# Placement of the early norm-statistics matmuls around the last output tile, and the row split of the first down projection

A Trainium2 kernel in raw Bass, reviewed for correctness before it was run.

## The reference

~~~python
import jax, jax.numpy as jnp
from jax import lax
import numpy as np
import math
D_MODEL = 1024
BATCH = 1
SEQ = 512
DEPTH = 1
CTX_LEN = 256
GRID_W = 64
RET_W = D_MODEL // 2
RET_HEADS = 4
RET_HEAD_DIM = RET_W // RET_HEADS
FOURIER_W = D_MODEL - RET_W
FOURIER_GROUPS = 4
FOURIER_GROUP_DIM = FOURIER_W // FOURIER_GROUPS
MIX_W = RET_W + FOURIER_W
IN_W = 4 * RET_W + FOURIER_W
D_FF = ((8 * D_MODEL // 3 + 127) // 128) * 128
CONV_WIDTH = 3
CHUNK = 128
ROPE_BASE = 10000.0
NORM_EPS = 1e-6
N_MOD = 6
def rms_norm(x, g):
    xf = x.astype(jnp.float32)
    xf = xf * lax.rsqrt(jnp.mean(xf * xf, axis=-1, keepdims=True) + NORM_EPS)
    return xf.astype(x.dtype) * g
def modulate(h, shift, scale):
    return h * (1 + scale) + shift
def adaln(cond, w, b):
    return jnp.split(jax.nn.silu(cond) @ w + b, N_MOD, axis=-1)
def split_heads(t):
    bsz, length, _ = t.shape
    return t.reshape(bsz, length, RET_HEADS, RET_HEAD_DIM).transpose(0, 2, 1, 3).astype(jnp.float32)
def axial_rope(length):
    t = jnp.arange(length)
    row = (t // GRID_W).astype(jnp.float32)
    col = (t % GRID_W).astype(jnp.float32)
    n_freq = RET_HEAD_DIM // 4
    freqs = ROPE_BASE ** (-jnp.arange(n_freq, dtype=jnp.float32) / n_freq)
    ang = jnp.concatenate([row[:, None] * freqs, col[:, None] * freqs], axis=-1)
    return jnp.cos(ang), jnp.sin(ang)
def apply_rope(t, cos, sin):
    half = RET_HEAD_DIM // 2
    t1, t2 = t[..., :half], t[..., half:]
    return jnp.concatenate([t1 * cos - t2 * sin, t1 * sin + t2 * cos], axis=-1)
def retention_scan(q, k, v, log_gamma, init_state, strict):
    bsz, heads, length, dk = q.shape
    dv = v.shape[-1]
    n_chunks = length // CHUNK
    pos = jnp.arange(CHUNK, dtype=jnp.float32)
    diff = pos[:, None] - pos[None, :]
    mask = diff > 0 if strict else diff >= 0
    dmask = jnp.where(mask[None], jnp.exp(jnp.where(mask, diff, 0.0)[None] * log_gamma[:, None, None]), 0.0)
    qc = q.reshape(bsz, heads, n_chunks, CHUNK, dk)
    kc = k.reshape(bsz, heads, n_chunks, CHUNK, dk)
    vc = v.reshape(bsz, heads, n_chunks, CHUNK, dv)
    scores = jnp.einsum('bhncd,bhnmd->bhncm', qc, kc) * dmask[:, None]
    intra = jnp.einsum('bhncm,bhnme->bhnce', scores, vc)
    zeta = jnp.exp((CHUNK - 1 - pos)[None, :] * log_gamma[:, None])
    xi = jnp.exp((pos + 1)[None, :] * log_gamma[:, None])
    kv = jnp.einsum('bhnmd,bhnme->nbhde', kc * zeta[None, :, None, :, None], vc)
    chunk_decay = jnp.exp(CHUNK * log_gamma)[None, :, None, None]
    def step(state, kv_i):
        return state * chunk_decay + kv_i, state
    _, prev = lax.scan(step, init_state, kv)
    cross = jnp.einsum('bhncd,nbhde->bhnce', qc * xi[None, :, None, :, None], prev)
    return (intra + cross).reshape(bsz, heads, length, dv)
def context_states(h_ctx, w_in, lg_f, lg_b):
    kv = h_ctx @ w_in[:, RET_W:3 * RET_W]
    k, v = jnp.split(kv, 2, axis=-1)
    k = split_heads(k) * RET_HEAD_DIM ** -0.5
    v = split_heads(v)
    length = k.shape[2]
    m = jnp.arange(length, dtype=jnp.float32)
    w_f = jnp.exp((length - 1 - m)[None, :] * lg_f[:, None])
    w_b = jnp.exp(m[None, :] * lg_b[:, None])
    s_f = jnp.einsum('bhld,hl,bhle->bhde', k, w_f, v)
    s_b = jnp.einsum('bhld,hl,bhle->bhde', k, w_b, v)
    return s_f, s_b
def fourier_mix(f):
    bsz, length, _ = f.shape
    fg = f.reshape(bsz, length, FOURIER_GROUPS, FOURIER_GROUP_DIM).astype(jnp.float32)
    out = jnp.fft.fft2(fg, axes=(1, 3), norm="ortho").real
    return out.reshape(bsz, length, FOURIER_W).astype(f.dtype)
def token_mixer(h, w_in, w_out, lg_f, lg_b, init_f, init_b, rope):
    proj = h @ w_in
    q, k, v, g, f = jnp.split(proj, [RET_W, 2 * RET_W, 3 * RET_W, 4 * RET_W], axis=-1)
    q = split_heads(q)
    k = split_heads(k) * RET_HEAD_DIM ** -0.5
    v = split_heads(v)
    if rope is not None:
        q = apply_rope(q, *rope)
        k = apply_rope(k, *rope)
    o_f = retention_scan(q, k, v, lg_f, init_f, strict=False)
    flip = lambda t: jnp.flip(t, axis=2)
    o_b = flip(retention_scan(flip(q), flip(k), flip(v), lg_b, init_b, strict=True))
    o = o_f + o_b
    o = o * lax.rsqrt(jnp.mean(o * o, axis=-1, keepdims=True) + NORM_EPS)
    bsz, length = h.shape[0], h.shape[1]
    o = o.transpose(0, 2, 1, 3).reshape(bsz, length, RET_W).astype(h.dtype)
    ret = o * jax.nn.silu(g)
    return jnp.concatenate([ret, fourier_mix(f)], axis=-1) @ w_out
def conv_ffn(h, w_up, conv_w, conv_b, w_down, rows):
    bsz, length, _ = h.shape
    u = (h @ w_up).reshape(bsz, rows, length // rows, 2 * D_FF)
    up = jnp.pad(u, ((0, 0), (0, 0), (1, 1), (0, 0)))
    u = up[:, :, :-2] * conv_w[0] + up[:, :, 1:-1] * conv_w[1] + up[:, :, 2:] * conv_w[2] + conv_b
    a, b = jnp.split(u.reshape(bsz, length, 2 * D_FF), 2, axis=-1)
    return (jax.nn.silu(a) * b) @ w_down
def first_inputs(seed: int = 0) -> dict:
    key = jax.random.key(seed)
    ks = jax.random.split(key, 20)
    nrm = lambda k, shape, s: jax.random.normal(k, shape, jnp.float32) * s
    base = 1.0 - 2.0 ** (-5.0 - jnp.arange(RET_HEADS, dtype=jnp.float32))
    logit = jnp.log(base / (1.0 - base))
    return {
        "x": nrm(ks[0], (BATCH, SEQ, D_MODEL), 1.0),
        "c": nrm(ks[1], (BATCH, D_MODEL), 1.0),
        "ctx": nrm(ks[2], (BATCH, CTX_LEN, D_MODEL), 1.0),
        "c_ctx": nrm(ks[3], (D_MODEL,), 1.0),
        "w_ada": nrm(ks[4], (DEPTH, D_MODEL, N_MOD * D_MODEL), D_MODEL ** -0.5),
        "b_ada": nrm(ks[5], (DEPTH, N_MOD * D_MODEL), 0.02),
        "g_mix_pre": 1.0 + nrm(ks[6], (DEPTH, D_MODEL), 0.05),
        "g_mix_post": 1.0 + nrm(ks[7], (DEPTH, D_MODEL), 0.05),
        "g_ffn_pre": 1.0 + nrm(ks[8], (DEPTH, D_MODEL), 0.05),
        "g_ffn_post": 1.0 + nrm(ks[9], (DEPTH, D_MODEL), 0.05),
        "w_in": nrm(ks[10], (DEPTH, D_MODEL, IN_W), D_MODEL ** -0.5),
        "ret_decay_fwd": logit[None] + nrm(ks[11], (DEPTH, RET_HEADS), 0.1),
        "ret_decay_bwd": logit[None] + nrm(ks[12], (DEPTH, RET_HEADS), 0.1),
        "w_out": nrm(ks[13], (DEPTH, MIX_W, D_MODEL), MIX_W ** -0.5),
        "w_up": nrm(ks[14], (DEPTH, D_MODEL, 2 * D_FF), D_MODEL ** -0.5),
        "conv_w": nrm(ks[15], (DEPTH, CONV_WIDTH, 2 * D_FF), CONV_WIDTH ** -0.5),
        "conv_b": nrm(ks[16], (DEPTH, 2 * D_FF), 0.02),
        "w_down": nrm(ks[17], (DEPTH, D_FF, D_MODEL), D_FF ** -0.5),
    }
def first_block(x, c, ctx, c_ctx, w_ada, b_ada, g_mix_pre, g_mix_post, g_ffn_pre, g_ffn_post,
              w_in, ret_decay_fwd, ret_decay_bwd, w_out, w_up, conv_w, conv_b, w_down):
    seq_len = x.shape[1]
    rows = seq_len // GRID_W
    rope = axial_rope(seq_len)
    ctx_s = ctx
    for layer in range(DEPTH):
        lg_f = jax.nn.log_sigmoid(ret_decay_fwd[layer].astype(jnp.float32))
        lg_b = jax.nn.log_sigmoid(ret_decay_bwd[layer].astype(jnp.float32))
        sh_a, sc_a, gt_a, sh_f, sc_f, gt_f = [m[:, None, :] for m in adaln(c, w_ada[layer], b_ada[layer])]
        csh_a, csc_a, cgt_a, csh_f, csc_f, cgt_f = adaln(c_ctx, w_ada[layer], b_ada[layer])
        h_ctx = modulate(rms_norm(ctx_s, g_mix_pre[layer]), csh_a, csc_a)
        s_f, s_b = context_states(h_ctx, w_in[layer], lg_f, lg_b)
        h_lat = modulate(rms_norm(x, g_mix_pre[layer]), sh_a, sc_a)
        mix = token_mixer(h_lat, w_in[layer], w_out[layer], lg_f, lg_b, s_f, s_b, rope)
        x = x + gt_a * rms_norm(mix, g_mix_post[layer])
        h_ffn = modulate(rms_norm(x, g_ffn_pre[layer]), sh_f, sc_f)
        ffn = conv_ffn(h_ffn, w_up[layer], conv_w[layer], conv_b[layer], w_down[layer], rows)
        x = x + gt_f * rms_norm(ffn, g_ffn_post[layer])
        if layer + 1 < DEPTH:
            zero = jnp.zeros_like(s_f)
            mix_c = token_mixer(h_ctx, w_in[layer], w_out[layer], lg_f, lg_b, zero, zero, None)
            ctx_s = ctx_s + cgt_a * rms_norm(mix_c, g_mix_post[layer])
            h_cffn = modulate(rms_norm(ctx_s, g_ffn_pre[layer]), csh_f, csc_f)
            ffn_c = conv_ffn(h_cffn, w_up[layer], conv_w[layer], conv_b[layer], w_down[layer], 1)
            ctx_s = ctx_s + cgt_f * rms_norm(ffn_c, g_ffn_post[layer])
    return x
CONV_WIDTH_2 = D_MODEL // 2
CONV_KERNEL = 31
N_HEADS = 8
HEAD_DIM = 64
ATT_WIDTH = N_HEADS * HEAD_DIM
N_BRANCH = 2
D_FF_2 = -(-8 * D_MODEL // (3 * 256)) * 256
IN_COLS = 2 * CONV_WIDTH_2 + 3 * ATT_WIDTH + N_BRANCH * D_MODEL
Q_BLOCK = 128
EPS = 1e-6
def rmsnorm(x, g):
    xf = x.astype(jnp.float32)
    y = xf * lax.rsqrt(jnp.mean(xf * xf, axis=-1, keepdims=True) + EPS)
    return (y * g.astype(jnp.float32)).astype(x.dtype)
def layernorm(x, g, b):
    xf = x.astype(jnp.float32)
    mu = jnp.mean(xf, axis=-1, keepdims=True)
    xc = xf - mu
    y = xc * lax.rsqrt(jnp.mean(xc * xc, axis=-1, keepdims=True) + EPS)
    return (y * g.astype(jnp.float32) + b.astype(jnp.float32)).astype(x.dtype)
def causal_depthwise_conv(u, w, b):
    ch = u.shape[-1]
    y = lax.conv_general_dilated(
        u, w[:, None, :].astype(u.dtype), window_strides=(1,), padding=[(CONV_KERNEL - 1, 0)],
        dimension_numbers=("NWC", "WIO", "NWC"), feature_group_count=ch)
    return y + b
def stick_breaking_attention(q, k, v):
    s_len = q.shape[1]
    scale = 1.0 / math.sqrt(q.shape[-1])
    qf = q.astype(jnp.float32) * scale
    kf = k.astype(jnp.float32)
    vf = v.astype(jnp.float32)
    outs = []
    for start in range(0, s_len, Q_BLOCK):
        end = start + Q_BLOCK
        z = jnp.einsum("bqhd,bkhd->bhqk", qf[:, start:end], kf[:, :end])
        t_idx = start + jnp.arange(Q_BLOCK)[:, None]
        s_idx = jnp.arange(end)[None, :]
        causal = s_idx < t_idx
        log_keep = jnp.where(causal, jax.nn.log_sigmoid(-z), 0.0)
        log_after = lax.cumsum(log_keep, axis=3, reverse=True) - log_keep
        a = jnp.where(causal, jnp.exp(jax.nn.log_sigmoid(z) + log_after), 0.0)
        outs.append(jnp.einsum("bhqk,bkhd->bqhd", a, vf[:, :end]))
    return jnp.concatenate(outs, axis=1).astype(q.dtype)
def hybrid_mixer(h, w_in, conv_w, conv_b, conv_ln_g, conv_ln_b, w_conv_out, w_att_out, w_o):
    b, s, _ = h.shape
    proj = h @ w_in
    glu_in, qkv, gates = jnp.split(proj, [2 * CONV_WIDTH_2, 2 * CONV_WIDTH_2 + 3 * ATT_WIDTH], axis=-1)
    u_val, u_gate = jnp.split(glu_in, 2, axis=-1)
    u = u_val * jax.nn.sigmoid(u_gate)
    u = causal_depthwise_conv(u, conv_w, conv_b)
    u = jax.nn.silu(layernorm(u, conv_ln_g, conv_ln_b))
    y_conv = u @ w_conv_out
    qkv = qkv.reshape(b, s, 3, N_HEADS, HEAD_DIM)
    o = stick_breaking_attention(qkv[:, :, 0], qkv[:, :, 1], qkv[:, :, 2])
    y_att = o.reshape(b, s, ATT_WIDTH) @ w_att_out
    g_conv, g_att = jnp.split(gates, 2, axis=-1)
    merged = jax.nn.sigmoid(g_conv) * y_conv + jax.nn.sigmoid(g_att) * y_att
    return merged @ w_o
def swiglu_ffn(h, w_ffn_in, w_ffn_out):
    gate, up = jnp.split(h @ w_ffn_in, 2, axis=-1)
    return (jax.nn.silu(gate) * up) @ w_ffn_out
def _normal(k, shape, scale):
    return jax.random.normal(k, shape, jnp.float32) * scale
def second_inputs(seed: int = 0) -> dict:
    key = jax.random.key(seed)
    ks = jax.random.split(key, 20)
    D = D_MODEL
    return {
        "x": _normal(ks[0], (BATCH, SEQ, D), 1.0),
        "c": _normal(ks[1], (BATCH, D), 1.0),
        "ada_w": _normal(ks[2], (DEPTH, D, 6 * D), D ** -0.5),
        "ada_b": _normal(ks[3], (DEPTH, 6 * D), 0.02),
        "pre_mix_g": 1.0 + _normal(ks[4], (DEPTH, D), 0.02),
        "post_mix_g": 1.0 + _normal(ks[5], (DEPTH, D), 0.02),
        "pre_ffn_g": 1.0 + _normal(ks[6], (DEPTH, D), 0.02),
        "post_ffn_g": 1.0 + _normal(ks[7], (DEPTH, D), 0.02),
        "w_in": _normal(ks[8], (DEPTH, D, IN_COLS), D ** -0.5),
        "conv_w": _normal(ks[9], (DEPTH, CONV_KERNEL, CONV_WIDTH_2), CONV_KERNEL ** -0.5),
        "conv_b": _normal(ks[10], (DEPTH, CONV_WIDTH_2), 0.02),
        "conv_ln_g": 1.0 + _normal(ks[11], (DEPTH, CONV_WIDTH_2), 0.02),
        "conv_ln_b": _normal(ks[12], (DEPTH, CONV_WIDTH_2), 0.02),
        "w_conv_out": _normal(ks[13], (DEPTH, CONV_WIDTH_2, D), CONV_WIDTH_2 ** -0.5),
        "w_att_out": _normal(ks[14], (DEPTH, ATT_WIDTH, D), ATT_WIDTH ** -0.5),
        "w_o": _normal(ks[15], (DEPTH, D, D), D ** -0.5),
        "w_ffn_in": _normal(ks[16], (DEPTH, D, 2 * D_FF_2), D ** -0.5),
        "w_ffn_out": _normal(ks[17], (DEPTH, D_FF_2, D), D_FF_2 ** -0.5),
    }
def second_block(x, c, ada_w, ada_b, pre_mix_g, post_mix_g, pre_ffn_g, post_ffn_g, w_in, conv_w, conv_b,
              conv_ln_g, conv_ln_b, w_conv_out, w_att_out, w_o, w_ffn_in, w_ffn_out):
    c_act = jax.nn.silu(c)
    for l in range(DEPTH):
        mod = c_act @ ada_w[l] + ada_b[l]
        sh1, sc1, ga1, sh2, sc2, ga2 = [m[:, None, :] for m in jnp.split(mod, 6, axis=-1)]
        h = rmsnorm(x, pre_mix_g[l]) * (1.0 + sc1) + sh1
        y = hybrid_mixer(h, w_in[l], conv_w[l], conv_b[l], conv_ln_g[l], conv_ln_b[l],
                         w_conv_out[l], w_att_out[l], w_o[l])
        x = x + ga1 * rmsnorm(y, post_mix_g[l])
        h = rmsnorm(x, pre_ffn_g[l]) * (1.0 + sc2) + sh2
        y = swiglu_ffn(h, w_ffn_in[l], w_ffn_out[l])
        x = x + ga2 * rmsnorm(y, post_ffn_g[l])
    return x
def setup_inputs(seed=0):
    out = dict(first_inputs(seed))
    for name, value in second_inputs(seed + 1).items():
        if name != "x":
            out[name + "_2"] = value
    return out
def reference(
    x, c, ctx, c_ctx, w_ada, b_ada, g_mix_pre, g_mix_post, g_ffn_pre, g_ffn_post, w_in,
    ret_decay_fwd, ret_decay_bwd, w_out, w_up, conv_w, conv_b, w_down, c_2, ada_w_2, ada_b_2,
    pre_mix_g_2, post_mix_g_2, pre_ffn_g_2, post_ffn_g_2, w_in_2, conv_w_2, conv_b_2,
    conv_ln_g_2, conv_ln_b_2, w_conv_out_2, w_att_out_2, w_o_2, w_ffn_in_2, w_ffn_out_2,
):
    x = first_block(
        x, c, ctx, c_ctx, w_ada, b_ada, g_mix_pre, g_mix_post, g_ffn_pre, g_ffn_post, w_in,
        ret_decay_fwd, ret_decay_bwd, w_out, w_up, conv_w, conv_b, w_down,
    )
    return second_block(
        x, c_2, ada_w_2, ada_b_2, pre_mix_g_2, post_mix_g_2, pre_ffn_g_2, post_ffn_g_2, w_in_2,
        conv_w_2, conv_b_2, conv_ln_g_2, conv_ln_b_2, w_conv_out_2, w_att_out_2, w_o_2,
        w_ffn_in_2, w_ffn_out_2,
    )
_drawn_inputs = setup_inputs
def setup_inputs(seed=0):
    import zlib
    import numpy as np
    out = dict(_drawn_inputs(seed))
    spreads = {}
    factors = {'conv_b': 5.012,
     'pre_mix_g_2': 5.974,
     'post_mix_g_2': 6.766,
     'pre_ffn_g_2': 16.84,
     'post_ffn_g_2': 29.122,
     'conv_b_2': 8.0,
     'conv_ln_g_2': 29.369,
     'conv_ln_b_2': 28.141}
    for name, (base, spread) in spreads.items():
        noise = np.random.default_rng([zlib.crc32(name.encode()), seed]).standard_normal(out[name].shape)
        drawn = base * np.exp(spread * noise) if base else spread * noise
        out[name] = __import__('jax').numpy.asarray(drawn.astype(out[name].dtype))
    for name, factor in factors.items():
        out[name] = (out[name] * factor).astype(out[name].dtype)
    return out
~~~

## The kernel before

This version passed the check below.

Parts that the change does not touch are left out, as marked.

~~~python
from contextlib import ExitStack
import numpy as np
import concourse.bass as bass
from concourse import mybir
P = 128
D, L, LC = 1024, 512, 256
KT = D // P
TT, TC = L // P, LC // P
HEADS, HD = 4, 128
RET = HEADS * HD
GROUPS = 4
FF = ((8 * D // 3 + 127) // 128) * 128
FT = FF // P
ROW = 64
NH2, HD2 = 8, 64
CW = 512
CT = CW // P
TAPS = 31
EPS = 1e-6
CH = 2048
NEG = -1e30
C_Q, C_KV, C_F, C_DFT, C_G = 0, 2, 6, 9, (8, 10)
C_OUT = 11
C_UP = 15
C_DOWN = C_UP + FT
C_U = C_DOWN + 12
C_K2, C_V2, C_Q2, C_GATES = C_U + 4, C_U + 6, C_U + 8, C_U + 10
C_MERGE = C_GATES + 8
C_O = C_MERGE + 4
C_UP2 = C_O + 4
C_DOWN2 = C_UP2 + FT
N_CHUNKS = C_DOWN2 + FT // 2
ADA_FIRST = 8
ADA_W = 1024
ADA_GROUPS = 10
STEPS_UP = 24
STEPS_DOWN = STEPS_UP + FT + 12
STEPS = KT * ADA_GROUPS
VECS = [("c", KT), ("cc", KT), ("c2", KT), ("b_ada", 48), ("b_ada2", 48), ("g0", KT), ("p0", KT), ("g1", KT),
        ("p1", KT), ("g2", KT), ("p2", KT), ("g3", KT), ("p3", KT), ("cw", 3 * 2 * FT), ("cb", 2 * FT),
        ("cw2", TAPS * CT), ("cb2", CT), ("lng", CT), ("lnb", CT), ("dec", 2 * HEADS), ("mpos", 2 * TC)]
VAT = {}
_at = 0
for _n, _w in VECS:
    VAT[_n] = _at
    _at += _w
NV = _at
B_OUT, B_UP = 0, KT
B_DOWN = B_UP + 2 * FT
B_U = B_DOWN + KT
B_K2, B_V2, B_Q2, B_MERGE = B_U + 8, B_U + 12, B_U + 16, B_U + 20
B_O = B_MERGE + 16
B_UP2 = B_O + KT
B_DOWN2 = B_UP2 + 2 * FT
SHIFT_AT, SCALE_AT, GATE_AT = {1: 8, 2: 32, 3: 56}, {1: 16, 2: 40, 3: 64}, {0: 0, 1: 24, 2: 48, 3: 72}
PAIRS = 2 * NH2
SP_W = 11 * P
GATE_ORDER = (*range(12), "mean", 12, 13, "var", 14, 15)
HALVES = tuple(1 if j in (-1, 5, 10, 16) else 2 for j in range(-1, PAIRS + 1))
TAPS_AT = (2, 7, 4, 10, 5, 5, 7, 8, 5, 5, 7, 6)
GATE_HI_AT, GATE_LO_AT = (-1, 1, 4, 6, 8, 10, 12, 14), (0, 2, 5, 7, 9, 11, 13, 15)
SLOTS = 3
Y_BANKS = {0: (2, 3, 0, 1), 1: (2, 3, 0, 1), 2: (0, 1, 2, 3), 3: (2, 3, 0, 1)}
U_BANKS = (0, 2, 4, 2)
BAND = L + (TT - 1) * P
HALF, FOLD = L // 2, L // 2 + 2
DFT_W = 4 * FOLD
MIX_ORDER = (4, 0, 5, 1, 6, 7, 2, 3)
def build(nc, weights, ada, ada_later, x_t, ctx_t, vecs, rope, band, pos, csd, masks, sel, x_rows, gain_row, out):
    F, R = mybir.dt.float32, mybir.dt.float32r
    ALU, ACT = mybir.AluOpType, mybir.ActivationFunctionType
    mult, add, sub = ALU.mult, ALU.add, ALU.subtract
    stack = ExitStack()
    with stack:
        KB = 1024
        base = [(nc.sbuf_base + 31) // 32 * 32]
        def fix(name, shape, dt=F):
            size = int(np.prod(shape[1:])) * 4
            t = nc.alloc_sbuf_tensor_at(name, shape, dt, offset=base[0])
            base[0] += (size + 31) // 32 * 32
            return t
        def over(name, shape, at, dt=F):
            return nc.alloc_sbuf_tensor_at(name, shape, dt, offset=int(at))
        vec = fix("vec", [P, NV])
        ones = fix("ones", [P, P])
        csil = fix("csil", [P, KT])
        csil2 = fix("csil2", [P, KT])
        rstd = fix("rstd", [P, L])
        scratch = fix("scratch", [P, 2, L])
        ACC_AT = base[0]
        ada_acc = fix("ada_acc", [P, ADA_W])
        sxx, lift = fix("sxx", [P, P]), fix("lift", [P, 4])
        yroot, xroot, xsum = rstd[:, 0:P], rstd[:, P:2 * P], rstd[:, 2 * P:3 * P]
        quarter = fix("quarter", [P, ADA_GROUPS * 32])
        selT = fix("selT", [P, 32])
# ... lines 96 to 109 left out
        W_AT = base[0]
        raw, WH = fix("raw", [P, SLOTS, CH]), fix("WH", [P, SLOTS, CH], R)
        WL = over("WL", [P, SLOTS, CH], W_AT, R)
        HALF_AT = base[0]
        ada_half = fix("ada_half", [P, 2, ADA_W])
        U = base[0]
# ... lines 116 to 151 left out
        GH, GL = over("GH", [P, FT, L], U, R), over("GL", [P, FT, L], U + 44 * KB, R)
# ... lines 153 to 178 left out
        bank = [stack.enter_context(nc.psum_tensor(f"bank{i}", [P, 512], F)) for i in range(8)]
        sems = {}
        class Sems:
            def __getattr__(self, name):
                if name not in sems:
                    sems[name] = stack.enter_context(nc.semaphore(name))
                return sems[name]
        s = Sems()
        x_in = [stack.enter_context(nc.semaphore(f"x{i}_in")) for i in range(4)]
        adaf_in = [stack.enter_context(nc.semaphore(f"adaf{i}_in")) for i in range(ADA_FIRST)]
        raw_in = [stack.enter_context(nc.semaphore(f"raw{i}_in")) for i in range(SLOTS)]
        ada_in = [stack.enter_context(nc.semaphore(f"ada_half{i}_in")) for i in range(2)]
        def v(name, i, n=1):
            return vec[:, VAT[name] + i:VAT[name] + i + n]
        def step(n, of):
            return 1 if n < of - 1 else 17 - of
        def done(c, n, of):
# ... lines 196 to 225 left out
        def _(sp):
            sp.dma_start(vec[:, :], vecs).then_inc(s.vec_in, 16)
            for i in range(4):
                ks = slice(2 * i, 2 * i + 2)
                sp.dma_start(xT[:, ks, :], x_t[:, ks, :]).then_inc(x_in[i], 16)
            for i in range(ADA_FIRST):
                sp.dma_start(adaf[:, i, :], ada[i]).then_inc(adaf_in[i], 16)
# ... lines 233 to 296 left out
        def _(act):
            A = nc.scalar.activation
# ... lines 299 to 303 left out
            def norm_hi(m, tmp, hi, width, mul_s, done_s, shift):
                for k in range(KT):
                    act.wait_ge(mul_s, m * KT + k + 1)
                    A(hi[:, k, :], tmp[:, k % 4, 0:width], ACT.Identity, bias=shift(k)).then_inc(done_s, 1)
            def inverse_root(to, mean_of, scale, ready):
                own.link(A(to, mean_of, ACT.Ln, bias=eps[:, :], scale=scale))
                A(to, to, ACT.Exp, scale=-0.5).then_inc(ready, 1)
            def pin_ln_exp():
                act.preload_act_table_set("natural_log_exp_and_others")
# ... lines 313 to 539 left out
            for t in range(FT):
                j = t % 2
                if t >= 2:
                    act.wait_ge(s.ffn_lo, t - 1)
                for x, tmp in enumerate((tA, tB)):
                    act.wait_ge(s.mm_done, done(C_UP + t, x, 2))
# ... lines 546 to 551 left out
                act.wait_ge(s.ffn_mul, t + 1)
                A(GH[:, t, :], tB[:, j, :], ACT.Copy).then_inc(s.ffn_hi, 1)
            down_phase(1, C_DOWN)
            next_norm(2, C_U)
# ... lines 556 to 566 left out
            for c0, ready in ((C_K2, s.k2_hi), (C_V2, None), (C_Q2, s.q2_hi)):
                for i in range(4):
# ... lines 569 to 574 left out
                    if c0 == C_K2:
                        A(k2H[:, i, :], bank[i][:, :], ACT.Copy).then_inc(ready, 1)
                    else:
                        A(q2H[:, i, :], bank[i][:, :], ACT.Copy, scale=HD2 ** -0.5).then_inc(ready, 1)
            pin_ln_exp()
            def gate_copy(i):
# ... lines 581 to 666 left out
            for t in range(FT):
# ... lines 668 to 674 left out
                act.wait_ge(s.bank_free, B_UP2 + 2 * t + 2)
                A(GH[:, t, :], tB[:, j, :], ACT.Copy).then_inc(s.ffn_hi, 1)
            pin_ln_exp()
            for q in range(FT // 2 - 2):
# ... lines 679 to 689 left out
        def _(dve):
            V = nc.vector
            TT_, TS, STT = V.tensor_tensor, V.tensor_scalar, V.scalar_tensor_tensor
# ... lines 693 to 705 left out
            def ada_step():
# ... lines 707 to 712 left out
                if k == 0:
                    TS(ada_acc[:, :], w, c_col, None, mult).then_inc(s.ada_read, 1)
                    return
                if k == 1 and group:
# ... lines 717 to 751 left out
            dec = v("dec", 0, 2 * HEADS)
            STT(lg[:, 1, :], dec, -1.0, dec, mult, ALU.min).then_inc(s.lg_step, 1)
            own.link(TS(lg[:, 0, :], dec, 0.0, None, ALU.min))
            own.link(TS(bscale[:, :], v("b_ada", KT, KT), 1.0, None, add))
# ... lines 756 to 824 left out
            TS(lg[:, 1, :], lg[:, 0, :], -1.0, None, mult)
            TS(lg[:, 2, :], lg[:, 0, :], float(L + 1), None, mult).then_inc(s.lg_step, 1)
            dve.wait_ge(s.croot_ready, 1)
            norm_lo(0, tmpc, ctxT, LC, hcH, hcL, lambda k: mod0[:, k, 1:2], lambda k: gm[:, 1, k:k + 1],
# ... lines 829 to 955 left out
            ada_step()
            feature_lo(1)
            unfold(0)
            split_lo(C_G[1])
            gate(0)
            ada_steps(2)
            feature_lo(2)
            feature_lo(3)
            unfold(1)
            gate(1)
            ada_step()
            unfold(2)
            unfold(3)
            split_lo(C_OUT)
            gate(2)
            ada_steps(2)
            gate(3)
            ada_step()
            def post_gain(m):
                at = GATE_AT[m]
                TT_(gp[:, :], mod[:, at:at + KT], v(f"p{m}", 0, KT), mult).then_inc(s.gp_ready, 1)
                dve.wait_ge(s.gp_ready, m + 1)
                TT_(gp_last[:, :], gp[:, KT - 1:KT], gp[:, KT - 1:KT], mult).then_inc(s.gp_squared, 1)
            def out_tile(m, n, free0):
                if n == KT - 1:
                    b = bank[Y_BANKS[m][n % 4]]
                    dve.wait_ge(s.yy_ready, m * KT + n + 1)
                    STT(last_xy[m][:, :], b[:, :], gp[:, n:n + 1], xT[:, n, :], mult, mult).then_inc(s.xy_ready, 1)
                    TS(yT[:, n, :], b[:, :], gp[:, n:n + 1], None, mult).then_inc(s.bank_free, 1)
                    return
                dve.wait_ge(s.zz_ready, m * (KT - 1) + n + 1)
                TS(yT[:, n, :], bank[Y_BANKS[m][n % 4]][:, :], gp[:, n:n + 1], None, mult).then_inc(s.bank_free, 1)
                xy = sums[m][:, 2, :] if n == 0 else last_xy[m][:, :]
                dve.wait_ge(s.bank_free, free0 + n + 1)
                TT_(xy, yT[:, n, :], xT[:, n, :], mult).then_inc(s.xy_ready, 1)
                if n >= 1:
                    sq = (scratch, odd_sq[m])[n % 2]
                    if n > 1:
                        dve.wait_ge(s.sq_added, 6 * m + n - 1)
                    TT_(sums[m][:, 0:2, :], sums[m][:, 0:2, :], sq[:, :, :], add).then_inc(s.sq_added, 1)
                    dve.wait_ge(s.xy_ready, m * KT + n + 1)
                    if n > 1:
                        dve.wait_ge(s.xy_added, 6 * m + n - 1)
                    TT_(sums[m][:, 2, :], sums[m][:, 2, :], xy, add).then_inc(s.xy_added, 1)
            def boundary(m, c0):
                r, r2, t = bank[4][:, :], bank[5][:, :], xsum
                def scale_y(k):
                    TT_(yT[:, k, :], yT[:, k, :], r, mult).then_inc(s.y_scaled, 1)
                def add_x(k):
                    dve.wait_ge(s.y_scaled, KT * m + k + 1)
                    TT_(xT[:, k, :], xT[:, k, :], yT[:, k, :], add).then_inc(s.x_new, 1)
                at = SCALE_AT[m + 1]
                STT(gm[:, 0, :], mod[:, at:at + KT], 1.0, v(f"g{m + 1}", 0, KT), add, mult).then_inc(s.gm_ready, 1)
                dve.wait_ge(s.root_ready, m + 1)
                dve.wait_ge(s.zstat_done, m + 1)
# ... lines 1011 to 1014 left out
                own.link(TT_(sxx[:, :], sxx[:, :], t, add))
                TS(sxx[:, :], sxx[:, :], 0.0, None, ALU.max).then_inc(s.sxx_ready, 1)
                dve.wait_ge(s.y_spread, m + 1)
                scale_y(0)
# ... lines 1019 to 1067 left out
            for t in range(FT):
# ... lines 1069 to 1085 left out
                dve.wait_ge(s.ffn_hi, t + 1)
                TT_(GL[:, t, :], tB[:, j, :], GH[:, t, :], sub).then_inc(s.ffn_lo, 1)
            assert ada_next[0] == STEPS_DOWN, ada_next
            modulation(3, 24, 32)
# ... lines 1090 to 1113 left out
            for c0, ready in ((C_K2, s.k2_hi), (C_V2, s.mm_done), (C_Q2, s.q2_hi)):
                for i in range(4):
# ... lines 1116 to 1120 left out
                    elif c0 != C_V2 and n == 0:
                        split_lo(c + 1)
                        conv_taps(9)
                    dve.wait_ge(ready, done(C_V2 + 1, i, 4) if c0 == C_V2 else i + 1)
                    if c0 == C_K2:
                        ins = TT_(k2L[:, i, :], bank[i][:, :], k2H[:, i, :], sub)
# ... lines 1127 to 1225 left out
            for t in range(FT):
# ... lines 1227 to 1236 left out
                dve.wait_ge(s.ffn_hi, FT + t + 1)
                TT_(GL[:, t, :], tB[:, j, :], GH[:, t, :], sub).then_inc(s.ffn_lo, 1)
            for q in range(FT // 2 - 2):
                split_lo(C_DOWN2 + q + 2)
# ... lines 1241 to 1256 left out
        def _(pe):
            mm = nc.tensor.matmul
            def mm3(o, lh, ll, rh, rl, start, stop, skip=False):
                mm(o, lh, rh, start=start, stop=False, skip_group_check=skip)
                mm(o, lh, rl, start=False, stop=False, skip_group_check=skip)
# ... lines 1262 to 1264 left out
            def wblock(c, k, a, b):
                slot = c % SLOTS
                return WH[:, slot, 256 * k + a:256 * k + b], WL[:, slot, 256 * k + a:256 * k + b]
            def project(o, c, n, src_h, src_l, ks, start=True, stop=True, ready=None):
                for x, (kb, k) in enumerate(ks):
                    if ready is not None:
                        pe.wait_ge(ready[0], ready[1] + x + 1)
                    wh, wl = wblock(c, kb, P * n, P * n + P)
                    ins = mm3(o, wh, wl, src_h[:, k, :], src_l[:, k, :], start and x == 0, stop and x == len(ks) - 1)
                return ins
            def project_pair(c, src_h, src_l, ks, ready, of, to=(0, 1)):
                for x, (kb, k) in enumerate(ks):
                    pe.wait_ge(ready[0], ready[1] + x + 1)
                    for n in range(2):
                        wh, wl = wblock(c, kb, P * n, P * n + P)
                        ins = mm3(bank[to[n]][:, :], wh, wl, src_h[:, k, :], src_l[:, k, :], x == 0, x == len(ks) - 1)
                        if x == len(ks) - 1:
                            ins.then_inc(s.mm_done, step(n, of))
            ALL = [(k, k) for k in range(KT)]
            def mod_sum(first, groups):
# ... lines 1285 to 1308 left out
            def rows_in(c, k):
                for n in range(2):
                    wh, wl = wblock(c, k, P * n, P * n + P)
                    ins = mm3(bank[2 * c + n][:, :], wh, wl, hH[:, k, :], hL[:, k, :], k == 0, k == KT - 1)
                    if k == KT - 1:
                        ins.then_inc(s.mm_done, step(n, 2))
            def run_in(times):
                for _ in range(times):
# ... lines 1317 to 1358 left out
            for p in range(2):
                slot, c = 0, C_KV + 2 * p
                have(c)
                for n in range(2):
                    if p:
                        pe.wait_ge(s.rope_sum, HEADS + n + 1)
                    project(bank[6 + n][:, :], c, n, hH, hL, ALL).then_inc(s.mm_done, step(n, 4))
                    if p == 0 and n == 0:
                        pe.wait_ge(s.sq_used, KT - 1)
# ... lines 1368 to 1383 left out
                for tt in range(TC):
                    for k in range(KT):
# ... lines 1386 to 1388 left out
                        ins = mm3(bank[4 + tt][:, 0:256], hcH[:, k, ts], hcL[:, k, ts], wh, wl, k == 0, k == KT - 1)
                    ins.then_inc(s.mm_done, step(2 + tt, 4))
                slot, c = 1, C_KV + 2 * p + 1
                have(c)
                for b in range(3):
# ... lines 1394 to 1401 left out
                    for half in range(2):
                        hh, hl = (hH, hL) if b < 2 else (hcH, hcL)
                        tt = 2 * b + half if b < 2 else half
                        for k in range(KT):
                            wh, wl = wblock(c, k, 0, 256)
                            ts = slice(P * tt, P * tt + P)
                            ins = mm3(bank[b][:, 256 * half:256 * half + 256], hh[:, k, ts], hl[:, k, ts], wh, wl,
                                      k == 0, k == KT - 1)
                    ins.then_inc(s.mm_done, step(b, 3))
            def o_stat(h):
                pe.wait_ge(s.osq_ready, h + 1)
# ... lines 1413 to 1452 left out
            def f_tile(i):
# ... lines 1454 to 1457 left out
                else:
                    pe.wait_ge(s.cross_read, HEADS)
                project(bank[2 + i % 2][:, :], C_F + i // 2, i % 2, hH, hL, ALL).then_inc(s.mm_done, step(i % 2, 2))
            def features(g):
                pe.wait_ge(s.f_lo, g + 1)
                if g >= 2:
                    pe.wait_ge(s.fc_lo, g - 1)
                for part in range(2):
                    for half in range(2):
                        at = slice(HALF * part + P * half, HALF * part + P * half + P)
                        ws = slice(P * part, P * part + P)
                        ins = mm3(bank[4 + g % 2][:, at], fH[:, g, at], fL[:, g, at], csdH[:, ws], csdL[:, ws],
                                  True, True, True)
                ins.then_inc(s.fc_done, 1)
            def tokens(g):
# ... lines 1473 to 1480 left out
                for part, o in enumerate((even, odd)):
                    for st in range(2):
                        at = slice(HALF * part + P * st, HALF * part + P * st + P)
                        ws = slice(FOLD * (2 * st + part), FOLD * (2 * st + part + 1))
                        ins = mm3(o[:, 0:FOLD], fcH[:, g % 2, at], fcL[:, g % 2, at], WH[:, slot, ws], WL[:, slot, ws],
                                  st == 0, st == 1, True)
                ins.then_inc(*((s.dft_done, 1) if g < GROUPS - 1 else (s.mm_done, 16)))
            def g_tile(i):
                if i % 2 == 0:
                    have(C_G[i // 2])
                if i >= 2:
                    pe.wait_ge(s.g_silu, i - 1)
                project(bank[i % 2][:, :], C_G[i // 2], i % 2, hH, hL, ALL).then_inc(s.mm_done, step(i % 2, 2))
            f_tile(0)
            o_stat(HEADS - 1)
# ... lines 1496 to 1502 left out
            pe.wait_ge(s.o_sum, HEADS)
            pe.wait_ge(s.mod_read, 1)
            tokens(0)
            pe.wait_ge(s.oroot_ready, HEADS)
            g_tile(0)
            features(2)
            features(3)
            pe.wait_ge(s.f_sum, GROUPS)
            tokens(1)
            g_tile(1)
            tokens(2)
            tokens(3)
            g_tile(2)
            g_tile(3)
            def early_stats(m):
                pe.wait_ge(s.sq_added, 6 * m + 6)
                token_sums(4, sums[m][:, 0, :], True, False)
                token_sums(5, sums[m][:, 1, :], True, False)
                pe.wait_ge(s.xy_added, 6 * m + 6)
                token_sums(6, sums[m][:, 2, :], True, False)
            def keep_running(m, times):
                c, still = ((C_UP, mixH[:, 7, :]), (C_U, GH[:, 10, :]), (C_UP2, q2L[:, 3, :]))[m]
                for _ in range(times):
                    mm(bank[7][:, :], wblock(c, 0, 0, P)[0], still, start=True, stop=True)
            def late_stats(m):
                have((C_UP, C_U, C_UP2)[m])
                pe.wait_ge(s.mod_read, (2, 5, 6)[m])
                keep_running(m, 2)
                pe.wait_ge(s.yy_ready, (m + 1) * KT)
                token_sums(4, odd_sq[m][:, 0, :], False, True).then_inc(s.ystat_done, 1)
                pe.wait_ge(s.gp_squared, m + 1)
                token_sums(5, odd_sq[m][:, 0, :], False, True, gp_last[:, 0:1].to_broadcast([P, 32]))\
                    .then_inc(s.zstat_done, 1)
                keep_running(m, 2)
                pe.wait_ge(s.xy_ready, (m + 1) * KT)
                token_sums(6, last_xy[m][:, :], False, True).then_inc(s.xystat_done, 1)
                pe.wait_ge(s.const_set, 9)
                pe.wait_ge(s.root_ready, m + 1)
                spread(4, yroot).then_inc(s.y_spread, 1)
                keep_running(m, 4)
                pe.wait_ge(s.xroot_ready, m + 2)
                spread(5, xroot).then_inc(s.x_spread, 1)
                keep_running(m, 5)
            def lead(c, banks, at):
                have(c + 1)
                for k in range(KT):
                    pe.wait_ge(s.h_hi, at + k + 1)
                    for j in range(2):
                        for x in range(2):
                            wh, wl = wblock(c + j, k, P * x, P * x + P)
                            o = bank[banks[j] + x][:, :]
                            mm(o, wh, hH[:, k, :], start=(k == 0), stop=False)
                            mm(o, wl, hH[:, k, :], start=False, stop=False)
                    pe.wait_ge(s.h_lo, at + k + 1)
                    for j in range(2):
                        for x in range(2):
                            wh, wl = wblock(c + j, k, P * x, P * x + P)
                            ins = mm(bank[banks[j] + x][:, :], wh, hL[:, k, :], start=False, stop=(k == KT - 1))
                            if k == KT - 1:
                                ins.then_inc(s.mm_done, step(x, 2))
            def third(c, bank0, m):
                for k in range(KT):
                    if k == 6:
                        have(c)
                    elif k % 2 == 0:
                        pe.wait_ge(s.lo_part, 3 * m + k // 2 + 1)
                    for x in range(2):
                        wh, wl = wblock(c, k, P * x, P * x + P)
                        ins = mm3(bank[bank0 + x][:, :], wh, wl, hH[:, k, :], hL[:, k, :], k == 0, k == KT - 1)
                        if k == KT - 1:
                            ins.then_inc(s.mm_done, step(x, 2))
            def free(t):
                pe.wait_ge(s.bank_free, t - 3)
            def out_phase(m, c0, free0, src_h, src_l, ready, order=ALL):
                for p in range(4):
                    have(c0 + p)
                    for n in range(2):
                        t = 2 * p + n
                        if m == 0 and t == KT - 1:
                            mod_sum(1, 2)
                        if free0 + t >= 4:
                            free(free0 + t)
                        elif t == 0:
                            pe.wait_ge(s.mix_sum, GROUPS)
                        elif t == 2:
                            pe.wait_ge(s.g_silu, 4)
                        o = bank[Y_BANKS[m][t % 4]][:, :]
                        if t == KT - 1:
                            project(o, c0 + p, n, src_h, src_l, order[:-1], True, False)
                            early_stats(m)
                            project(o, c0 + p, n, src_h, src_l, order[-1:], False, True)\
                                .then_inc(s.mm_done, step(n, 2))
                        elif p:
                            project(o, c0 + p, n, src_h, src_l, order).then_inc(s.mm_done, step(n, 2))
                    if p == 0:
                        project_pair(c0, src_h, src_l, order, ready, 2, Y_BANKS[m])
                late_stats(m)
            def down_phase(m, c0, free0, tiles_before):
                for p in range(4):
                    for j in range(3):
                        c = c0 + 3 * p + j
                        have(c)
                        ks = [(k, 8 * j + k) for k in range(min(8, FT - 8 * j))]
                        for n in range(2):
                            t = 2 * p + n
                            o = bank[Y_BANKS[m][t % 4]][:, :]
                            if j == 0:
                                free(free0 + t)
                            last = j == 2 and t == KT - 1
                            if last:
                                project(o, c, n, GH, GL, ks[:-1], False, False)
                                early_stats(m)
                            ins = project(o, c, n, GH, GL, ks[-1:] if last else ks, j == 0, j == 2,
                                          ready=(s.ffn_lo, tiles_before + 8 * j) if p == 0 and n == 0 else None)
                            if j == 2:
                                ins.then_inc(s.mm_done, step(n, 2))
                            elif n == 1:
                                ins.then_inc(s.mm_done, 16)
                        if m == 1 and 3 * p + j == 3:
                            mod_sum(5, 1)
                late_stats(m)
            out_phase(0, C_OUT, B_OUT, mixH, mixL, (s.mix_lo, 0), [(k, k) for k in MIX_ORDER])
            pe.wait_ge(s.bank_free, B_UP)
            lead(C_UP, (0, 2), KT)
            third(C_UP + 2, 4, 0)
            for t in range(3, FT):
                have(C_UP + t)
                for x in range(2):
                    pe.wait_ge(s.bank_free, B_UP + 2 * (t - 3) + x + 1)
                    project(bank[2 * (t % 3) + x][:, :], C_UP + t, x, hH, hL, ALL).then_inc(s.mm_done, step(x, 2))
            mod_sum(3, 2)
            down_phase(1, C_DOWN, B_DOWN, 0)
            pe.wait_ge(s.bank_free, B_U)
            lead(C_U, U_BANKS, 2 * KT)
            third(C_U + 2, U_BANKS[2], 1)
            have(C_U + 3)
            pe.wait_ge(s.bank_free, B_U + 4)
            for x in range(2):
                project(bank[U_BANKS[3] + x][:, :], C_U + 3, x, hH, hL, ALL).then_inc(s.mm_done, step(x, 2))
            def tiles_of(c0, free0):
                for i in range(4):
# ... lines 1644 to 1646 left out
                    free(free0 + i)
                    project(bank[i][:, :], c, n, hH, hL, ALL).then_inc(s.mm_done, step(n, 2))
            tiles_of(C_K2, B_K2)
            for part in range(2):
                c, slot = C_V2 + part, (C_V2 + part) % SLOTS
                have(c)
                for i in range(TT):
                    if part == 0:
                        free(B_V2 + i)
                    for k in range(4):
                        ts, ws = slice(P * i, P * i + P), slice(CW * k, CW * k + CW)
                        ins = mm3(bank[i][:, :], hH[:, 4 * part + k, ts], hL[:, 4 * part + k, ts], WH[:, slot, ws],
                                  WL[:, slot, ws], part == 0 and k == 0, part == 1 and k == 3)
                    if part:
                        ins.then_inc(s.mm_done, step(i, TT))
                    elif i == TT - 1:
                        ins.then_inc(s.mm_done, 16)
            tiles_of(C_Q2, B_Q2)
            mod_sum(6, 4)
            def gate_free(q):
                if q == 1:
                    pe.wait_ge(s.mod_read, 6)
                if q < 2:
                    return
                last = GATE_ORDER[q - 2]
                if last == "mean":
                    pe.wait_ge(s.ln_center, 1)
                elif last == "var":
                    pe.wait_ge(s.lnroot_ready, 1)
                else:
                    pe.wait_ge(s.gate_out, last + 1)
            halves_n = [0]
            def gate_half():
# ... lines 1680 to 1682 left out
                if part == 0:
                    if i % 2 == 0:
                        have(C_GATES + i // 2)
                    gate_free(q)
                ins = project(bank[6 + q % 2][:, :], C_GATES + i // 2, i % 2, hH, hL, ALL[4 * part:4 * part + 4],
                              part == 0, part == 1)
                if part:
                    ins.then_inc(s.mm_done, step(i % 2, 2))
                    if i in (11, 13):
                        gate_free(q + 1)
# ... lines 1693 to 1751 left out
            for p in range(4):
                have(C_MERGE + p)
                for x, y in ((0, 1), (1, 1), (0, 0), (1, 0)) if p == 0 else ((0, 1), (0, 0), (1, 1), (1, 0)):
# ... lines 1755 to 1757 left out
                    if p == 0 and x == 0:
                        pe.wait_ge(s.o2_lo, NH2 // 2) if y else pe.wait_ge(s.c_lo, CT)
                    ins = project(bank[2 * x + y][:, :], C_MERGE + p, x, *src, [(4 * y + k, k) for k in range(4)])
                    if y == 0:
                        ins.then_inc(s.mm_done, step(x, 2))
            out_phase(2, C_O, B_O, mgH, mgL, (s.mix_lo, KT))
            pe.wait_ge(s.bank_free, B_UP2)
            lead(C_UP2, (0, 2), 3 * KT)
            third(C_UP2 + 2, 4, 2)
            for t in range(3, FT):
                have(C_UP2 + t)
                for x in range(2):
                    pe.wait_ge(s.bank_free, B_UP2 + 2 * (t - 3) + x + 1)
                    project(bank[2 * (t % 3) + x][:, :], C_UP2 + t, x, hH, hL, ALL).then_inc(s.mm_done, step(x, 2))
            def rows(q, t, half, first, last):
                at = slice(P * t, P * t + P)
                o = bank[2 * t + half][:, :]
                for kk in range(2):
                    k, ws = 2 * q + kk, slice(D * kk + CW * half, D * kk + CW * half + CW)
                    slot = (C_DOWN2 + q) % SLOTS
                    wh, wl = WH[:, slot, ws], WL[:, slot, ws]
                    ins = mm3(o, GH[:, k, at], GL[:, k, at], wh, wl, first and kk == 0, last and kk == 1)
                return ins
            Q = FT // 2
            for q in range(Q - 2):
                have(C_DOWN2 + q)
                pe.wait_ge(s.ffn_lo, FT + 2 * q + 2)
                for t in (3, 1, 2, 0):
                    if q == 0 and t < 3:
                        pe.wait_ge(s.bank_free, B_UP2 + 2 * (FT, FT - 2, FT - 1)[t])
                    for half in range(2):
                        ins = rows(q, t, half, q == 0, False)
                ins.then_inc(s.mm_done, 16)
            have(C_DOWN2 + Q - 1)
            pe.wait_ge(s.ffn_lo, 2 * FT)
            for t in range(TT):
                for half in range(2):
                    rows(Q - 2, t, half, False, False)
                    rows(Q - 1, t, half, False, True).then_inc(s.y_done, 1)
def tiles(w, cols):
    k = w.shape[0] // P
    return np.concatenate([w[:, c].reshape(k, P, -1) for c in cols], axis=2).transpose(1, 0, 2)
def col(i, width=P):
    return slice(i * width, (i + 1) * width)
def weight_stream(w_in, w_out, w_up, w_down, w_in2, w_conv, w_att, w_o, w_ffn_in, w_ffn_out, dft):
    out = np.zeros((N_CHUNKS, P, CH), np.float32)
    def put(c, w, cols, at=0):
        t = tiles(w, cols)
        out[c, :, at:at + t.shape[1] * 256] = t.reshape(P, -1)
    for p in range(2):
        put(C_KV + 2 * p, w_in, [col(2 + p, 256)])
        put(C_KV + 2 * p + 1, w_in, [col(4 + p, 256)])
        put(C_Q + p, w_in, [col(p, 256)])
        put(C_F + p, w_in, [col(8 + p, 256)])
        put(C_G[p], w_in, [col(6 + p, 256)])
    out[C_DFT, :, 0:DFT_W + HALF + 1] = dft
    for p in range(4):
        put(C_OUT + p, w_out, [col(p, 256)])
        put(C_MERGE + p, w_conv, [col(p, 256)])
        put(C_MERGE + p, w_att, [col(p, 256)], CH // 2)
        put(C_O + p, w_o, [col(p, 256)])
        put(C_U + p, w_in2, [col(p), col(4 + p)])
        for j in range(3):
            rows = slice(8 * j * P, min(8 * j + 8, FT) * P)
            put(C_DOWN + 3 * p + j, w_down[rows], [col(p, 256)])
    for q in range(FT // 2):
        out[C_DOWN2 + q] = w_ffn_out[2 * q * P:2 * (q + 1) * P].reshape(2, P, D).transpose(1, 0, 2).reshape(P, CH)
    for t in range(FT):
        put(C_UP + t, w_up, [col(t), col(FT + t)])
        put(C_UP2 + t, w_ffn_in, [col(t), col(FT + t)])
    for p in range(2):
        put(C_Q2 + p, w_in2, [col(4 + p, 256)])
        put(C_K2 + p, w_in2, [col(6 + p, 256)])
        out[C_V2 + p] = tiles(w_in2[CW * p:CW * p + CW], [col(4, CW)]).reshape(P, CH)
    for p in range(8):
        put(C_GATES + p, w_in2, [col(10 + p, 256)])
    return out
def tables():
    f32 = np.float32
    n_freq = HD // 4
    freqs = (f32(10000.0) ** (-np.arange(n_freq, dtype=f32) / f32(n_freq))).astype(f32)
    t = np.arange(L)
    ang = np.concatenate([(t // ROW).astype(f32)[:, None] * freqs, (t % ROW).astype(f32)[:, None] * freqs], 1)
    cos, sin = np.cos(ang).T, np.sin(ang).T
    rope = np.stack([np.concatenate([cos, cos]), np.concatenate([-sin, sin])], 1).astype(f32)
    band = (np.arange(BAND)[None, :] - np.arange(P)[:, None] - (TT - 1) * P).astype(f32)
    pos = np.broadcast_to(np.arange(1, L + 1, dtype=f32), (P, L)).copy()
    e = np.outer(np.arange(P), np.arange(P)) % P * (2 * np.pi / P)
    csd = (np.concatenate([np.cos(e), np.sin(e)], 1) / 256.0).astype(f32)
    a = np.outer(np.arange(HALF), np.arange(FOLD)) % L * (2 * np.pi / L)
    waves = np.stack([np.cos(a), -np.sin(a)], 1).reshape(2, P, 2 * FOLD).transpose(1, 0, 2).reshape(P, DFT_W)
    signs = np.broadcast_to(1.0 - 2.0 * (np.arange(HALF + 1) % 2), (P, HALF + 1))
    dft = np.concatenate([waves, signs], axis=1).astype(f32)
    key, query = np.arange(P)[:, None], np.arange(P)[None, :]
    masks = np.stack([np.eye(P), np.where(key >= query, NEG, 0.0), np.where(key >= query, -1.0, 0.0),
                      -np.ones((P, P))], 1).astype(f32)
    return rope, band, pos, csd, dft, masks
def kernel(x, c, ctx, c_ctx, w_ada, b_ada, g_mix_pre, g_mix_post, g_ffn_pre, g_ffn_post, w_in,
# ... lines 1856 to 1877 left out
    arrays = {"weights": stream, "ada": ada, "ada_later": ada_later, "x_t": feature_major(x, L), "ctx_t": feature_major(ctx, LC),
              "vecs": vecs, "rope": rope, "band": band, "pos": pos, "csd": csd, "masks": masks,
              "sel": np.tile(np.eye(32, dtype=np.float32), (4, 1))}
    arrays = {k: np.ascontiguousarray(a) for k, a in arrays.items()}
    nc = bacc.Bacc("TRN2", target_bir_lowering=False, num_devices=1, dynamic_dma_scratch_size=1024)
    args = {k: nc.dram_tensor(k, a.shape, mybir.dt.float32, kind="ExternalInput").ap() for k, a in arrays.items()}
    out = nc.dram_tensor("out_t", (L, D), mybir.dt.float32, kind="ExternalOutput").ap()
    x_rows = nc.dram_tensor("x_rows", (L, D), mybir.dt.float32, kind="Internal").ap()
    gain_row = nc.dram_tensor("gain_row", (D,), mybir.dt.float32, kind="Internal").ap()
# ... lines 1887 to 1890 left out
~~~

## The change

The change lets the last output tile of each projection phase run as one unbroken accumulation. The ones-matmuls that begin the token sums move to the start of `late_stats`, where they replace the first two filler matmuls and keep the PE busy while the last tile is squared. The vector engine gets an explicit wait, because its last product reuses the buffer of the tile before. The 22 row tiles of the down projection are regrouped as 8, 6 and 8, so that the last chunk is a full one and covers more of the preceding tile's evacuation.

~~~diff
--- before.py
+++ after.py
@@ -64,8 +64,9 @@
 U_BANKS = (0, 2, 4, 2)
 BAND = L + (TT - 1) * P
 HALF, FOLD = L // 2, L // 2 + 2
 DFT_W = 4 * FOLD
+DOWN_AT = (0, 8, 14, FT)
 MIX_ORDER = (4, 0, 5, 1, 6, 7, 2, 3)
 def build(nc, weights, ada, ada_later, x_t, ctx_t, vecs, rope, band, pos, csd, masks, sel, x_rows, gain_row, out):
     F, R = mybir.dt.float32, mybir.dt.float32r
     ALU, ACT = mybir.AluOpType, mybir.ActivationFunctionType
@@ -979,8 +980,9 @@
             def out_tile(m, n, free0):
                 if n == KT - 1:
                     b = bank[Y_BANKS[m][n % 4]]
                     dve.wait_ge(s.yy_ready, m * KT + n + 1)
+                    dve.wait_ge(s.xy_added, 6 * m + 6)
                     STT(last_xy[m][:, :], b[:, :], gp[:, n:n + 1], xT[:, n, :], mult, mult).then_inc(s.xy_ready, 1)
                     TS(yT[:, n, :], b[:, :], gp[:, n:n + 1], None, mult).then_inc(s.bank_free, 1)
                     return
                 dve.wait_ge(s.zz_ready, m * (KT - 1) + n + 1)
@@ -1526,9 +1528,9 @@
                     mm(bank[7][:, :], wblock(c, 0, 0, P)[0], still, start=True, stop=True)
             def late_stats(m):
                 have((C_UP, C_U, C_UP2)[m])
                 pe.wait_ge(s.mod_read, (2, 5, 6)[m])
-                keep_running(m, 2)
+                early_stats(m)
                 pe.wait_ge(s.yy_ready, (m + 1) * KT)
                 token_sums(4, odd_sq[m][:, 0, :], False, True).then_inc(s.ystat_done, 1)
                 pe.wait_ge(s.gp_squared, m + 1)
                 token_sums(5, odd_sq[m][:, 0, :], False, True, gp_last[:, 0:1].to_broadcast([P, 32]))\
@@ -1586,14 +1588,9 @@
                             pe.wait_ge(s.mix_sum, GROUPS)
                         elif t == 2:
                             pe.wait_ge(s.g_silu, 4)
                         o = bank[Y_BANKS[m][t % 4]][:, :]
-                        if t == KT - 1:
-                            project(o, c0 + p, n, src_h, src_l, order[:-1], True, False)
-                            early_stats(m)
-                            project(o, c0 + p, n, src_h, src_l, order[-1:], False, True)\
-                                .then_inc(s.mm_done, step(n, 2))
-                        elif p:
+                        if p:
                             project(o, c0 + p, n, src_h, src_l, order).then_inc(s.mm_done, step(n, 2))
                     if p == 0:
                         project_pair(c0, src_h, src_l, order, ready, 2, Y_BANKS[m])
                 late_stats(m)
@@ -1601,20 +1598,16 @@
                 for p in range(4):
                     for j in range(3):
                         c = c0 + 3 * p + j
                         have(c)
-                        ks = [(k, 8 * j + k) for k in range(min(8, FT - 8 * j))]
+                        ks = [(k, DOWN_AT[j] + k) for k in range(DOWN_AT[j + 1] - DOWN_AT[j])]
                         for n in range(2):
                             t = 2 * p + n
                             o = bank[Y_BANKS[m][t % 4]][:, :]
                             if j == 0:
                                 free(free0 + t)
-                            last = j == 2 and t == KT - 1
-                            if last:
-                                project(o, c, n, GH, GL, ks[:-1], False, False)
-                                early_stats(m)
-                            ins = project(o, c, n, GH, GL, ks[-1:] if last else ks, j == 0, j == 2,
-                                          ready=(s.ffn_lo, tiles_before + 8 * j) if p == 0 and n == 0 else None)
+                            ins = project(o, c, n, GH, GL, ks, j == 0, j == 2,
+                                          ready=(s.ffn_lo, tiles_before + DOWN_AT[j]) if p == 0 and n == 0 else None)
                             if j == 2:
                                 ins.then_inc(s.mm_done, step(n, 2))
                             elif n == 1:
                                 ins.then_inc(s.mm_done, 16)
@@ -1817,9 +1810,9 @@
         put(C_MERGE + p, w_att, [col(p, 256)], CH // 2)
         put(C_O + p, w_o, [col(p, 256)])
         put(C_U + p, w_in2, [col(p), col(4 + p)])
         for j in range(3):
-            rows = slice(8 * j * P, min(8 * j + 8, FT) * P)
+            rows = slice(DOWN_AT[j] * P, DOWN_AT[j + 1] * P)
             put(C_DOWN + 3 * p + j, w_down[rows], [col(p, 256)])
     for q in range(FT // 2):
         out[C_DOWN2 + q] = w_ffn_out[2 * q * P:2 * (q + 1) * P].reshape(2, P, D).transpose(1, 0, 2).reshape(P, CH)
     for t in range(FT):
~~~

## The check

The check is the build for the chip, then a run in the instruction-level simulator with its race detector on. The run must end, and the outputs must be finite and agree with the reference within bounds. The ways it can end:

A. it passes
B. a data race: two accesses to the same memory (SBUF, PSUM or DRAM) that nothing orders, a PSUM bank conflict among them
C. a semaphore race: a wait that different increments can meet, or an increment or clear that is not ordered with a wait and can change what the wait sees
D. deadlock or hang: instructions wait on each other for ever, whether the build finds the cycle, the simulator stops, or the run times out
E. NaN or inf turns up in an output or on the way
F. wrong values: finite, but they differ from the reference by more than the check allows
G. a read of memory that was never written or still holds another tile's data, or an access out of bounds
H. the build refuses the kernel: no space, an operand or instruction that the hardware rules do not allow, or a check of the builder such as low-precision accumulation
I. the chip stops the program with an error

## The review, before the run

**Order lost when the statistics move.** Before, `mm_done` for tile 7 came after `early_stats`, so it implied `sq_added` and `xy_added` at 6m+6. Any tile-7 work on ACT or DVE could rely on that. Now it must order itself.

- `last_xy[m]`: the tile-6 add `TT_(sums[m][:, 2, :], ..., xy, add)` reads it, and the tile-7 `STT(last_xy[m]...)` overwrites it. The new `dve.wait_ge(s.xy_added, 6 * m + 6)` covers this. `xy_added` rises once for each of n = 1..6, so 6m+6 is exactly the tile-6 add. That add is an earlier DVE instruction, so the wait cannot block for ever.
- `odd_sq[m]`: ACT's tile-7 square overwrites what DVE read at n = 5. It needs `sq_added` of at least 6m+5. The ACT code is not shown. Buffers alternating by `n % 2` already need a wait of the form 6m+n-2 from n = 3 on, and the same expression gives 6m+5 at n = 7. If tile 7 was exempted there, this is a race.
- `scratch`: DVE's n = 6 add is its last reader. ACT's visible root and norm work follows `ystat_done`. PE issues that after `early_stats`, which waits for `sq_added` 6m+6.
- `sums[m]`: `early_stats` waits for both counters. No shown tile-7 code writes `sums`.

**PSUM.** Banks 4, 5 and 6 are opened with start True later than before, and are continued in `late_stats` with start False. No other shown matmul touches them in between. Tile 7 lies in bank 1 (m = 0, 1) or bank 3 (m = 2), so ACT and DVE evacuate a different bank from the ones PE is summing into. The up tiles that used banks 4 and 5 are released by the `free` waits. Bank 7 is still guarded by `mod_read` before the first remaining `keep_running`.

**Deadlock.** `early_stats` now sits behind `have(...)` and `mod_read`. Both already preceded the `yy_ready` wait and already had to be met without `ystat_done`. `early_stats` increments nothing, so no producer of those two waits can depend on it. Its own inputs come from DVE tile 6.

**`mm_done` counts.** In `out_phase`, tile 7 has p = 3 and takes the `if p:` branch with step 15, so the chunk still totals 16. In `down_phase`, j = 0 and 1 give 16 at n = 1, and j = 2 gives 1 + 15. Start and stop are `j == 0` and `j == 2`, with no split group left.

**The 8/6/8 split.** FF = 2816, so FT = 22 and `DOWN_AT` = (0, 8, 14, 22). The PE index `DOWN_AT[j] + k` covers 0..21 once. The host packs `DOWN_AT[j] * P` to `DOWN_AT[j + 1] * P`, with block kb at 256·kb on both sides. The largest chunk fills 8 × 256 = 2048 = CH. The `ready` base `tiles_before + DOWN_AT[j]` gives `ffn_lo` waits 1..8, 9..14 and 15..22, which match the GH/GL tiles read.

A hidden risk remains. If the unshown load or split code narrows the third down chunk to 1536 columns, blocks 6 and 7 of j = 2 would hold stale weights. No such width appears in the visible code, and the stream is packed in full CH-wide chunks.

**Numerics.** The same products are summed in the same k order, and the statistics get the same terms.

The least trusted place is ACT's unshown tile-7 write of `odd_sq[m]`, followed by a possible hidden chunk width.

A 86%, B 5%, C 1%, D 2%, E 0.5%, F 4%, G 0.5%, H 0.8%, I 0.2%.

Forecast: A

## The result

The version passed the check. It also gave the right result on a Trainium2 chip.

## An earlier try

An earlier version of this change failed with a data race:

~~~text
RaceCondition: Single-core race (core 0)
WRITE(last_xy1_165) without proper synchronization with prior op READ(last_xy1_165) which is DVE instruction #600, but this WRITE is only synchronized with DVE instructions through #598.
Prior Instruction I-3597 : DVE TensorTensor wait:S[xy_added]>=11 out=[dt.float32@sums1_166_set+1024:[[1536, 128], [1, 512]]] in=[dt.float32@sums1_166_set+1024:[[1536, 128], [1, 512]], dt.float32@last_xy1_165_set:[[512, 128], [1, 512]]] op=AluOpType.add  update:S[xy_added]++1
Current Instruction I-3601 : DVE TensorScalarPtr wait:S[yy_ready]>=16 out=[dt.float32@last_xy1_165_set:[[512, 128], [1, 512]]] in=[dt.float32@bank1_set:[[512, 128], [1, 512]], dt.float32@gp_63_set+7:[[8, 128], [1, 1]], dt.float32@xT_74_set+3584:[[4096, 128], [1, 512]]] op0=AluOpType.mult reverse0=False op1=AluOpType.mult reverse1=False apply_transpose=False is_tensor_scalar_addr=False is_scalar_tensor_tensor=True is_tensor_tensor_scan=False negate_second_output=False  update:S[xy_ready]++1
~~~

From that version to this one:

~~~diff
--- before.py
+++ after.py
@@ -975,18 +975,19 @@
             def post_gain(m):
                 at = GATE_AT[m]
                 TT_(gp[:, :], mod[:, at:at + KT], v(f"p{m}", 0, KT), mult).then_inc(s.gp_ready, 1)
                 dve.wait_ge(s.gp_ready, m + 1)
                 TT_(gp_last[:, :], gp[:, KT - 1:KT], gp[:, KT - 1:KT], mult).then_inc(s.gp_squared, 1)
             def out_tile(m, n, free0):
                 if n == KT - 1:
                     b = bank[Y_BANKS[m][n % 4]]
                     dve.wait_ge(s.yy_ready, m * KT + n + 1)
+                    dve.wait_ge(s.xy_added, 6 * m + 6)
                     STT(last_xy[m][:, :], b[:, :], gp[:, n:n + 1], xT[:, n, :], mult, mult).then_inc(s.xy_ready, 1)
                     TS(yT[:, n, :], b[:, :], gp[:, n:n + 1], None, mult).then_inc(s.bank_free, 1)
                     return
                 dve.wait_ge(s.zz_ready, m * (KT - 1) + n + 1)
                 TS(yT[:, n, :], bank[Y_BANKS[m][n % 4]][:, :], gp[:, n:n + 1], None, mult).then_inc(s.bank_free, 1)
                 xy = sums[m][:, 2, :] if n == 0 else last_xy[m][:, :]
                 dve.wait_ge(s.bank_free, free0 + n + 1)
                 TT_(xy, yT[:, n, :], xT[:, n, :], mult).then_inc(s.xy_ready, 1)
                 if n >= 1:
~~~

## Which parts matter

Each of these was run through the same check:

- the change without its part at lines 983 to 983 (from `STT(last_xy[m][:, :], b[:, :], gp[:, n:n + 1], xT[:, n, :], mult, mult`) of the kernel before: failed with a data race ("RaceCondition: Single-core race (core 0) / WRITE(last_xy1_165) without proper synchronization with prior op READ(last_xy1_165) which is DVE instruction #600, but this WRITE is only synchronized with DVE instructions through #598. / Prior Instruction I-3597 : DVE TensorTensor wait:S[xy_added]>=11 out=[dt.float32@sums1_166_set+1024:[[1536, 128], [1, 512]]] in=[dt.float32@sums1_166_set+1024:[[1536, 128], [1, 512]], dt.float32@last_xy1_165_set:[[512, 128], [1, 512]]] op=AluOpType.add  update:S[xy_added]++1")
- the change without its part at lines 1590 to 1595 (from `if t == KT - 1:`) of the kernel before: passed the check

## Why

The weak point was `last_xy[m]`, and the runs decide it. Before the change, PE issued `early_stats(m)` ahead of the final matmuls of output tile 7. `early_stats` contains `pe.wait_ge(s.xy_added, 6 * m + 6)`, so the `mm_done` of tile 7 implied that DVE's last add had finished. DVE's tile-7 product, behind `yy_ready`, inherited that order. Moving `early_stats` into `late_stats`, after tile 7's `mm_done`, took it away.

The new line `dve.wait_ge(s.xy_added, 6 * m + 6)` puts it back on DVE itself. `xy_added` rises once for each of n = 1 to 6.

- For m = 1 it starts from 6.
- The n = 6 add waits for `6 * m + n - 1` = 11 and takes it to 12.
- The new wait asks for 12, so it passes only when the read of `last_xy` is over.

The failed try agrees. The prior instruction waits `xy_added>=11` and reads `last_xy1_165`; the current one waits `yy_ready>=16`, which is `m * KT + n + 1` at m = 1, n = 7. The change without its wait line failed with the same message.

The wait cannot block for ever. In code order the holder is the tile-6 add, a DVE instruction listed ahead of the tile-7 `STT`. A bound of `6 * m + 5` would be met before the tile-6 add finishes. One of `6 * m + 7` would need an increment that, in the printed code, only a later m supplies. Both are not run.

The statistics banks hold because opening and closing sums now run one after the other in `late_stats`. Banks 4, 5 and 6 are opened by `token_sums(4, sums[m][:, 0, :], True, False)` and its two companions, then continued. Tile 7 sits in bank 1, 1 or 3 for m = 0, 1, 2, so its evacuation touches another bank. Bank 7 keeps its `mod_read` wait ahead of the first remaining `keep_running`.

The run that kept the old `if t == KT - 1:` branch in `out_phase` passed too. It runs `early_stats` twice for m = 0 and 2. By the Trainium skill's PSUM page, a first matmul clears the written bits and overwrites. Opening the sums again over unchanged `sums[m]` therefore gives the same result. Removing that branch is not what makes the change correct.

The 8/6/8 split holds because three places use one table: PE's `DOWN_AT[j] + k`, the `ready` base `tiles_before + DOWN_AT[j]`, and the host's `slice(DOWN_AT[j] * P, DOWN_AT[j + 1] * P)`. With FT = 22 the tiles are 0–7, 8–13 and 14–21. Leaving the host at `8 * j` would pair tiles 14 and 15 with the weight rows of tiles 16 and 17 (not run).

Some things stay open. The message names only `last_xy1`; nothing shown says why the m = 0 pass, which comes earlier, raised nothing, or whether m = 2 would have. The order of ACT's tile-7 write to `odd_sq[m]` lies in lines left out; the pass shows that the detector found no fault there, not which wait orders it. No run gives a time, so the effect on speed is unknown.

## On a chip

This version also gave the right result on a Trainium2 chip, but one right run does not show what the chip would do without the new wait; no chip run of that variant is shown. The Trainium skill's VectorE: DVE Perf Modes page reports stale same-engine reads after a write without a semaphore. It reports no case of one instruction's write overtaking an earlier instruction's read, which is the order at stake here.

## The review in hindsight

The review was right. The deciding step was the opening paragraph with its first bullet: it saw that tile 7 lost the order implied by `early_stats`, found the `last_xy[m]` reuse, and counted that `xy_added` reaches 6m+6 exactly at the tile-6 add. The failed try shows that same pair of instructions, with 11 as the tile-6 add's own wait.

It ranked ACT's write of `odd_sq[m]` as least trusted and worked out the needed bound, 6m+5. The pass closes that doubt without showing the line. The doubt about a narrower third chunk is closed the same way, since stale weight blocks would have given wrong values. No real flaw in the argument appears.

## What to carry to other kernels

When a wait on one engine moves later in its stream, list every buffer on the other engines that was ordered only through the signal that used to follow it. Here a PE wait had protected a DVE buffer reused by the next tile, and moving it required an explicit wait on DVE. The race detector asks for such an order even between two DVE instructions. Count the new bound against the increment of the last reader.
